# A change to a kernel

A Trainium2 kernel in raw Bass. Each change is traced through the code before it is run; then its result is given, and at the end why.

## The inputs

From the reference program:

~~~python
D_MODEL = 1024
BATCH = 1
SEQ = 256
DEPTH = 1
DEC_BATCH = 8
DEC_SEQ = 1
PAST_LEN = 2048
PAGE_SIZE = 128
D_MIX = D_MODEL
CONV_CH = D_MIX // 2
CONV_WIDTH = 31
GDN_HEADS = 4
GDN_DK = 128
GDN_DV = 128
GDN_QK = GDN_HEADS * GDN_DK
GDN_V = GDN_HEADS * GDN_DV
QKV_CH = 2 * GDN_QK + GDN_V
SHORT_CONV = 4
GDN_CHUNK = 64
N_MEM = 256
X_HEADS = 4
X_HEAD_DIM = D_MODEL // X_HEADS
N_EXPERTS = 32
TOP_K = 4
D_EXPERT = D_MODEL
SWIGLU_LIMIT = 7.0
SWIGLU_ALPHA = 1.702
NORM_EPS = 1e-6
OFF_QKV = 2 * CONV_CH
OFF_Z = OFF_QKV + QKV_CH
OFF_A = OFF_Z + GDN_V
OFF_B = OFF_A + GDN_HEADS
P_IN = OFF_B + GDN_HEADS
kernel_name = 'hymba_conformer_gdn_moe_step'
~~~

The reference program's inputs, by name, type and shape:

~~~text
x_prompt: float32 [1, 256, 1024]
mem_prompt: float32 [1, 256, 1024]
x_sample: float32 [8, 1, 1024]
state_conformer_conv: float32 [1, 8, 30, 512]
state_gdn_conv: float32 [1, 8, 3, 1536]
state_gdn: float32 [1, 8, 4, 128, 128]
cache_mem_k: float32 [1, 8, 256, 4, 256]
cache_mem_v: float32 [1, 8, 256, 4, 256]
w_in: float32 [1, 1024, 3080]
b_glu: float32 [1, 1024]
w_dw: float32 [1, 31, 512]
b_dw: float32 [1, 512]
ln_g: float32 [1, 512]
ln_b: float32 [1, 512]
w_sc: float32 [1, 4, 1536]
a_log: float32 [1, 4]
dt_bias: float32 [1, 4]
g_onorm: float32 [1, 128]
w_out: float32 [1, 1024, 1024]
g_mix: float32 [1, 1024]
g_xattn: float32 [1, 1024]
g_mem: float32 [1, 1024]
w_xq: float32 [1, 1024, 1024]
w_mk: float32 [1, 1024, 1024]
w_mv: float32 [1, 1024, 1024]
w_xo: float32 [1, 1024, 1024]
g_moe: float32 [1, 1024]
w_router: float32 [1, 1024, 32]
b_router: float32 [1, 32]
w_gu: float32 [1, 32, 1024, 2048]
b_gu: float32 [1, 32, 2048]
w_dn: float32 [1, 32, 1024, 1024]
b_dn: float32 [1, 32, 1024]
g_final: float32 [1024]
~~~

## The kernel

This version passes the check below. Parts that the changes do not touch are left out, as marked.

~~~python
import math
from contextlib import ExitStack
import concourse.bass as bass
from concourse import mybir
ALU = mybir.AluOpType
ACT = mybir.ActivationFunctionType
AX = mybir.AxisListType
F32 = mybir.dt.float32
I32 = mybir.dt.int32
U32 = mybir.dt.uint32
P = 128
def pre_moe_jobs(levels, sample_groups):
# ... lines 13 to 54 left out
def bass_hymba_step(nc, a, outs):
    (x_prompt, mem_prompt, x_sample, st_conf, st_short, st_gdn, cache_k, cache_v, w_in, b_glu, w_dw, b_dw,
     ln_g, ln_b, w_sc, a_log, dt_bias, g_onorm, w_out, g_mix, g_xattn, g_mem, w_xq, w_mk, w_mv, w_xo, g_moe,
     w_router, b_router, w_gu, b_gu, w_dn, b_dn, g_final) = a
    (y_prompt, y_sample, o_conf_p, o_short_p, o_gdn_p, o_mem_k, o_mem_v, o_conf_s, o_short_s, o_gdn_s) = outs
    TP = x_prompt.shape[1]
    TS = x_sample.shape[0]
    T = TP + TS
    D = x_prompt.shape[2]
    KT = D // P
    NT = TP // P
    H = st_gdn.shape[2]
    BH = TS * H
    E = w_gu.shape[1]
# ... lines 69 to 73 left out
    CF = w_dw.shape[2] // P
# ... lines 75 to 78 left out
    SLOTS = 64
    RANKED = SLOTS - x_sample.shape[0]
# ... lines 81 to 85 left out
    ROWS = [(0, 0, P), (1, P, P), (2, TP, TS)]
    with ExitStack() as ctx:
        def sb(name, shape, dt=F32):
            t = ctx.enter_context(nc.sbuf_tensor(name, shape, dt))
            return t[tuple(slice(None) for _ in shape)]
        sems = {}
        def sem(name):
# ... lines 93 to 114 stand in the diff
        def drained(ins, key):
            ins.then_inc(sem(f"drained{job(key) % 8}"), 1)
        def wait_filled(eng, *key):
            eng.wait_ge(sem(f"filled{job(key) % 8}"), uses(key))
        def wait_drained(eng, *key):
            eng.wait_ge(sem(f"drained{job(key) % 8}"), uses(key))
# ... lines 121 to 124 left out
        def carve(base, at, n, dims=None, **sizes):
            v = base[:, at:at + n]
            return v.rearrange(dims, **sizes) if dims else v
        ident = sb("ident", [P, P])
# ... lines 129 to 131 left out
        iota = sb("iota", [P, 2 * SLOTS])
        par = sb("par", [P, 2, P])
        xT = sb("xT", [P, KT, T])
        hT = sb("hT", [P, KT, T])
        mix = sb("mix", [P, KT, T])
        rn = sb("rn", [P, 2, T])
        folded = sb("folded", [P, T])
        fold = sb("fold", [P, E])
        sig = sb("sig", [P, 2, T])
        wab = sb("wab", [P, KT, E])
        iota_s = wab.rearrange("p k n -> p (k n)")[:, 0:2 * SLOTS]
        own_slot = wab.rearrange("p k n -> p (k n)")[:, 2 * SLOTS:2 * SLOTS + E]
        wr = sb("wr", [P, KT, E])
        br_bc = sb("br_bc", [P, E])
        small = sb("small", [P, 512])
        eps_t = sb("eps_t", [P, 4])
        inv_len = carve(region_m, 0, 2 * H * T, "p (f t) -> p f t", f=2 * H)
        x_tok = carve(region_m, 0, 3 * D, "p (t d) -> p t d", t=3)
        xn_tok = carve(region_m, 3 * D, 3 * D, "p (t d) -> p t d", t=3)
# ... lines 151 to 159 left out
        mix_sq = mix
        def tiles(base, at):
            return [carve(base, at + c * 512, 512, "p (h n) -> p h n", h=H) for c in range(NT)]
# ... lines 163 to 173 left out
        memT = carve(region_m, 0, KT * NMEM, "p (c t) -> p c t", c=KT)
        mkT = carve(region_m, 2048, KT * NMEM, "p (c t) -> p c t", c=KT)
        mem_tok = carve(region_p, 3204, 2 * D, "p (t d) -> p t d", t=2)
        mk_tok = carve(region_m, 4096, 2 * D, "p (t d) -> p t d", t=2)
        mv_tok = carve(region_m, 6144, 2 * D, "p (t d) -> p t d", t=2)
        qT = carve(region_p, 0, KT * T, "p (c t) -> p c t", c=KT)
        oT = carve(region_p, 2112, KT * T, "p (c t) -> p c t", c=KT)
        probs = carve(region_p, 4224, 2048, "p (t h m) -> p t h m", t=NT, h=XH)
# ... lines 182 to 187 left out
        k_pad = rn[:, 0, 0:P].rearrange("p (j r) -> p j r", j=4)
        v_pad = rn[:, 0, P:2 * P].rearrange("p (j r) -> p j r", j=4)
        k_row = rn[:, 1, 0:P]
        qk_s = rn[:, 1, P:P + 64].rearrange("p (m f j) -> p m f j", m=2, f=2 * H)
        v_s = rn[:, 1, P + 64:P + 64 + BH]
        s_prod = [carve(region_p, 2112 + 512 * m, 512) for m in range(2)]
        v_blocks = carve(region_p, 5252, 8 * P, "p (r n) -> p r n", r=8)
        s_pr = mix[0:BH, 0, 0:NMEM]
        q_s = mix[0:TS, 2:6, :].rearrange("p a b -> p (a b)")[:, 0:D]
        s_attn_rows = mix[:, 2:4, :].rearrange("p a b -> p (a b)")[:, 0:512]
        s_pT = mix[:, 6:8, :].rearrange("p a b -> p (a b)")[:, 0:2 * TS * BH].rearrange("p (m b c) -> p m b c", m=2, b=TS)
# ... lines 199 to 204 stand in the diff
        lg_rep = carve(region_p, 3200, 3 * (E + 4), "p (t e) -> p t e", t=3)
        top8 = carve(region_p, 3328, 24, "p (t e) -> p t e", t=3)
        key8 = carve(region_p, 3360, 24, "p (t e) -> p t e", t=3)
        mask = carve(region_p, 3392, 3 * E, "p (t e) -> p t e", t=3)
        gate = carve(region_p, 3488, 3 * E, "p (t e) -> p t e", t=3)
        posm = carve(region_p, 3584, 3 * E, "p (t e) -> p t e", t=3)
# ... lines 211 to 213 left out
        sel = carve(region_p, 4000, 3 * SLOTS, "p (t s) -> p t s", t=3)
        gsel = carve(region_p, 4192, 3 * P, "p (t s) -> p t s", t=3)
        scat = carve(region_p, 4576, T)
        one_hot = carve(region_p, 4840, SLOTS)
# ... lines 218 to 221 left out
        act_rows = carve(region_p, 6952, 512)
        y_rows = carve(region_p, 7464, 512)
        hg = carve(region_p, 7976, 512, "p (c m) -> p c m", c=4)
        act_t = carve(region_p, 8488, 512, "p (c m) -> p c m", c=4)
        bias_sb = carve(region_p, 9000, D)
# ... lines 227 to 229 left out
        q_scratch = nc.dram_tensor("q_scratch", (TS, D), F32, kind="Internal").ap()
        PR = {}
        at = 0
        for name, n in (("mix", 8), ("xattn", 8), ("mem", 8), ("moe", 8), ("b_glu", 8),
# ... lines 234 to 242 left out
        ab = small[:, 0:24].rearrange("p (t n) -> p t n", t=3)
        dtb = small[:, 24:28]
        alog = small[:, 28:32]
        ealog = small[:, 32:36]
        tt_ = small[:, 36:48].rearrange("p (t n) -> p t n", t=3)
        ta = small[:, 48:60].rearrange("p (t n) -> p t n", t=3)
        g_log = small[:, 60:72].rearrange("p (t n) -> p t n", t=3)
        beta = small[:, 72:84].rearrange("p (t n) -> p t n", t=3)
        eb = small[:, 84:96].rearrange("p (t n) -> p t n", t=3)
        gs = small[:, 96:120]
        ge = small[:, 120:144]
        bg = small[:, 144:152]
        s_rhs = small[:, 160:224]
        s_eg = small[:, 224:256]
        s_beta = small[:, 256:288]
        s_kq = small[:, 288:320]
        s_r = small[:, 320:352]
        s_v = small[:, 352:384]
        s_o = small[:, 384:416]
        nmx = small[:, 416:424]
        ssum = small[:, 424:432]
        srec = small[:, 432:440]
        smx = small[:, 440:444]
        x_ss = small[:, 444:447]
        x_rs = small[:, 448:451]
        m_ss = small[:, 452:454]
# ... lines 269 to 277 stand in the diff
        GROUPS = [("qkv", w_in, 1024), ("qkv", w_in, 1536), ("qkv", w_in, 2048), ("z", w_in, 2560),
                  ("glu_b", w_in, 512), ("glu_a", w_in, 0), ("mk", w_mk, 0), ("mk", w_mk, 512),
                  ("mv", w_mv, 0), ("w_out", w_out, 0), ("w_out", w_out, 512), ("xq", w_xq, 0), ("xq", w_xq, 512),
                  ("mv", w_mv, 512), ("xo", w_xo, 0), ("xo", w_xo, 512)]
        LAST = [("qkv", 3), ("qkv", 7), ("qkv", 11), ("z", 3), ("glu_b", 3), ("glu_a", 3), ("mk", 1), ("mk", 3),
                ("mv", 1), ("w_out", 3), ("w_out", 7), ("xq", 3), ("xq", 7), ("mv", 3), ("xo", 3), ("xo", 7)]
        def wslot(g):
            return ring[:, 2 * (g % 4):2 * (g % 4) + 2, :].rearrange("p s n -> p (s n)").rearrange(
                "p (k n) -> p k n", k=KT)
        block = ctx.enter_context(nc.Block())
        PIECES = 6
        NSLOT = 8
        UNROLL = 4
# ... lines 291 to 294 left out
        EXTRA = NSLOT
        extra = [v.rearrange("p a b -> p (a b)")[:, 0:2 * D] for v in (hT, mix)]
# ... lines 297 to 302 left out
        def gu_rows(j, v):
            return extra[v] if j == EXTRA else piece_slot(j)[:, 2 * v * D:2 * (v + 1) * D]
# ... lines 305 to 309 left out
        def _(sp):
# ... lines 311 to 313 left out
            def load_kv(i):
# ... lines 315 to 328 left out
                src = (cache_k if i < TS else cache_v)[0, i % TS].rearrange("(t p) h d -> p t (h d)", p=P)
                sp.dma_start(kv[i % NKV], src).then_inc(sem(f"kv{i % NKV}"), 16)
            def param(row0, n, src):
                sp.dma_start(rows[row0:row0 + n, 0, :], src).then_inc(sem("param_in"), 16)
            for g, (_, w, c0) in enumerate(GROUPS):
# ... lines 334 to 344 left out
                if g == 7:
# ... lines 346 to 350 left out
                    for c in range(NT):
# ... lines 352 to 374 left out
            src = piece_src(EXTRA // PIECES, EXTRA % PIECES)
            for v in range(2):
                sp.dma_start(extra[v], src[:, 2 * v * D:2 * (v + 1) * D]).then_inc(sem(f"piece{EXTRA}"), 16)
# ... lines 378 to 383 left out
            with sp.Fori(1, nq) as q:
                e0 = (q * UNROLL) % E
                for n in range(PIECES * UNROLL):
                    j = slot_of(n, False)
                    sp.wait_ge(sem("piece_used"), PIECES * UNROLL * q + (n - NSLOT + 1))
# ... lines 389 to 400 stand in the diff
            pool.memset(ident[:, :], 0.0)
            pool.memset(tri[:, :], 1.0)
            pool.memset(tri_strict[:, :], 1.0)
            pool.memset(masks, 0.0)
            pool.memset(eps_t[:, 0:1], EPS)
            pool.memset(eps_t[:, 1:2], -0.5 * math.log(P))
            pool.memset(eps_t[:, 2:3], 1.0)
            pool.memset(eps_t[:, 3:4], -0.5 * math.log(XD))
            pool.memset(wab[:, :, 2 * H:E], 0.0)
            pool.iota(iota[:, :], [[0, 2], [1, SLOTS]], 1, 0, allow_small_or_imprecise_dtypes=True).then_inc(
                sem("const0"), 1)
            pool.wait_ge(sem("const0"), 1)
            pool.memset(iota[:, :].rearrange("p (u s) -> p u s", u=2)[:, :, RANKED:SLOTS], -1e6)
            pool.affine_select(out=ident[:, :], in_=ident[:, :], compare_op=ALU.not_equal, fill=1.0, base=0,
# ... lines 415 to 420 left out
            for j in range(4):
                ins = pool.tensor_copy(pick[:, j, :, :].rearrange("p k h -> p (k h)"), ident[:, 33 * j:33 * j + 29:4])
# ... lines 423 to 439 left out
            pool.iota(iota_s, [[0, 2], [1, SLOTS]], 1, 0, allow_small_or_imprecise_dtypes=True).then_inc(
# ... lines 441 to 460 left out
            for t in range(2):
                for hf in range(2):
                    wait_drained(pool, "mk", 2 * hf + t)
# ... lines 464 to 467 left out
            for b in range(TS):
                if b >= 4:
                    pool.wait_ge(sem("k_used"), b - 3)
                pool.dma_start(q_bc[:, b % 4, :], q_scratch[b:b + 1, :].to_broadcast([P, D])).then_inc(
# ... lines 472 to 478 left out
            pool.dma_start(bias_sb[0:E, :], b_gu[0, :, 0:D]).then_inc(sem("biases_in"), 16)
            pool.dma_start(bias_sb[E:2 * E, :], b_gu[0, :, D:2 * D]).then_inc(sem("biases_in"), 16)
# ... lines 481 to 483 left out
        def _(pe):
# ... lines 485 to 516 left out
            def fold_rows(key, src, n):
                open_bank(pe, key)
                wait_drained(pe, src)
                pe.wait_ge(sem("fold"), 1)
# ... lines 521 to 530 left out
            for key in sorted(JOB, key=JOB.get):
# ... lines 532 to 568 left out
                elif kind == "qkv":
                    project(key, key[1] // 4, key[1] % 4, hT, T, lambda k: wait_drained(pe, "xn_t", k))
# ... lines 571 to 585 left out
                elif kind in ("decay_row", "beta_row"):
                    c = key[1]
                    src = (inv_x if kind == "decay_row" else inv_t)[c]
# ... lines 589 to 695 left out
                elif kind in ("s_krow", "s_vrow"):
                    open_bank(pe, key)
                    pe.wait_ge(sem("k_pad" if kind == "s_krow" else "v_pad"), 1)
                    src = k_pad if kind == "s_krow" else v_pad
# ... lines 700 to 894 left out
                elif kind == "h_tok":
                    t, hf = divmod(key[1], 2)
                    _, r0, m = ROWS[t]
# ... lines 898 to 924 left out
            def turn(n, dst_bank, s):
                for c in range(4):
                    ins = pe.transpose(bank[dst_bank][:, c * P:(c + 1) * P], n[:, c * P:(c + 1) * P], ident[:, :])
                ins.then_inc(sem(s), 1)
# ... lines 929 to 932 left out
            def turn_gates(i, n=6):
                pe.wait_ge(sem("gsel_ready"), i + 1)
                for t, r0, m in ROWS:
                    ins = pe.transpose(bank[n][:, r0:r0 + m], gsel[0:m, t, :], ident[0:m, 0:m])
                ins.then_inc(sem("scat_t"), 1)
# ... lines 938 to 942 left out
            def scatter(i, part):
# ... lines 944 to 946 left out
                for n in range(4 * part, 4 * part + 4):
# ... lines 948 to 951 left out
                    if n >= 4:
                        pe.wait_ge(sem("scat_added"), 8 * i + (n - 2))
                    pe.matmul(bank[SCATTER_BANKS[n % 4]][:, 0:T], y_rows[u * SLOTS:(u + 1) * SLOTS, c * P:(c + 1) * P],
                              scat[u * SLOTS:(u + 1) * SLOTS, :], start=True, stop=True).then_inc(
                        sem("scattered"), 1)
            gather(0, 2)
            stay_busy(bank[4], 3, 1)
            turn_gathered(0)
            stay_busy(bank[4], 3, 1)
            pe.wait_ge(sem("biases_in"), 16 * 3)
            def place_free(i):
                pe.wait_ge(sem("gu_read"), i + 1)
                pe.wait_ge(sem("scat_added"), 8 * i + 1)
                pe.wait_ge(sem("hg_ready"), i + 2)
            def weights(q, u, first, s, stop=False):
# ... lines 967 to 969 left out
                for v in range(2):
                    x_k = hg[:, 2 * (s % 2) + v, (s // 2) * SLOTS:(s // 2 + 1) * SLOTS]
                    w = gu_rows(j, v)
                    for g in range(2):
                        ins = halves(g, x_k, w[:, g * D:g * D + 512], w[:, g * D + 512:(g + 1) * D],
# ... lines 975 to 981 left out
            def second_weights(q, u, first, pieces=(4, 5)):
                pe.wait_ge(sem("act_t_ready"), UNROLL * q + u + 1)
                for s in pieces:
# ... lines 985 to 988 left out
                    for v in range(4):
                        ins = halves(5, act_t[:, v, (s - 4) * SLOTS:(s - 3) * SLOTS],
                                     w[:, v * D:v * D + 512], w[:, v * D + 512:(v + 1) * D],
                                     False, s == 5 and v == 3)
                    ins.then_inc(sem("piece_used"), 1)
            def item(q, u, first):
# ... lines 995 to 1000 left out
                turn_gates(i)
# ... lines 1002 to 1005 left out
                turn(act_rows, 4, "act_turned")
# ... lines 1007 to 1014 left out
                    item(q, u, False)
            for u in range(UNROLL - 1):
                item(last_quad, u, False)
            u = UNROLL - 1
            last = last_quad * UNROLL + u
# ... lines 1020 to 1040 stand in the diff
            weights(last_quad, u, False, 3, True)
            add_bias(1, 1, False, True).then_inc(sem("gu_done"), 1)
            pe.wait_ge(sem("scat_sb"), last + 1)
            scatter_rows(0, False)
# ... lines 1045 to 1064 stand in the diff
                act.dma_start(dst, src).then_inc(sem(s), 16)
            load(rows[PR["mix"]:PR["mix"] + 8, 0, :], g_mix[0].rearrange("(c p) -> c p", p=P), "gmix_in")
            load(short_rows, st_short[0].rearrange("b j c -> (b j) c"), "short_in")
            load(dtb, dt_bias[0:1, :].to_broadcast([P, H]), "ab_par")
            load(alog, a_log[0:1, :].to_broadcast([P, H]), "ab_par")
            load(wab[:, :, 0:2 * H], w_in[0, :, 3072:3080].rearrange("(k p) n -> p k n", p=P), "wab_in")
            chain = [0]
            def link(ins):
                chain[0] += 1
                ins.then_inc(sem("act_step"), 1)
                act.wait_ge(sem("act_step"), chain[0])
            def ln_exp_table():
                act.preload_act_table_set("natural_log_exp_and_others")
            def inv_root(key, width, scale):
                wait_filled(act, *key)
                link(act.activation(rn[:, 1, 0:width], ps(key)[:, 0:width], ACT.Ln, bias=eps_t[:, 0:1], scale=scale))
                drained(act.activation(rn[:, 0, 0:width], rn[:, 1, 0:width], ACT.Exp, scale=-0.5), key)
                wait_drained(act, *key)
            def gain_and_square(kind, d, gain, sq, h_sem, sq_sem):
                wait_drained(act, kind, d)
                act.mul(hT[:, d, :], xT[:, d, :], pcol(gain, d)).then_inc(sem(h_sem), 1)
                act.activation(sq[:, d * T:(d + 1) * T], xT[:, d, :], ACT.Square).then_inc(sem(sq_sem), 1)
            def token_roots(key, n, dst, s, bias):
                wait_filled(act, *key)
                link(act.activation(dst[0:n, :], ps(key)[0:n, 0:6:2], ACT.Ln, bias=eps_t[0:n, 0:1], scale=1.0 / D))
                drained(act.activation(dst[0:n, :], dst[0:n, :], ACT.Exp, scale=-0.5, bias=bias), key)
# ... lines 1091 to 1093 left out
            act.activation(xn_tok[:, 0, :], x_tok[:, 0, :], ACT.Square, accum_out=x_ss[:, 0:1]).then_inc(
# ... lines 1095 to 1097 left out
            link(act.activation(x_rs, x_ss, ACT.Ln, bias=eps_t[:, 0:1], scale=1.0 / D))
            act.activation(x_rs, x_rs, ACT.Exp, scale=-0.5).then_inc(sem("x_rs"), 1)
            act.wait_ge(sem("x_rs"), 1)
            act.mul(xn_tok[:, 1, :], x_tok[:, 1, :], x_rs[:, 1:2]).then_inc(sem("xn1"), 1)
            wait_drained(act, "gmix")
            for c in range(1, 8, 2):
                wait_filled(act, "xn_t", c)
                drained(act.mul(hT[:, c, :], ps(("xn_t", c))[:, 0:T], pcol("mix", c)), ("xn_t", c))
# ... lines 1106 to 1108 left out
            load(br_bc, b_router[0:1, :].to_broadcast([P, E]), "wr_in")
            def softplus_parts():
# ... lines 1111 to 1113 left out
                link(act.activation(ta, ta, ACT.Exp, scale=-1.0))
                link(act.activation(ta, ta, ACT.Ln, bias=eps_t[:, 2:3]))
                link(act.activation(ealog, alog, ACT.Exp))
                act.activation(eb, ab[:, :, 4:8], ACT.Exp, scale=-1.0).then_inc(sem("softplus"), 1)
# ... lines 1118 to 1123 left out
            for f in range(QF):
# ... lines 1125 to 1128 left out
                if 1 <= f <= 8:
                    wait_filled(act, "x_t", f - 1)
                    drained(act.copy(xT[:, f - 1, :], ps(("x_t", f - 1))[:, 0:T]), ("x_t", f - 1))
# ... lines 1132 to 1146 left out
            for f in range(2 * H):
                act.wait_ge(sem("qkv_silu"), f + 1)
                act.activation(mix_sq[:, f, :], qkv[:, f, :], ACT.Square).then_inc(sem("qk_sq"), 1)
            ln_exp_table()
            act.wait_ge(sem("gs"), 1)
            act.activation(ge, gs, ACT.Exp).then_inc(sem("ge"), 1)
            for c in range(NT):
# ... lines 1154 to 1156 left out
                drained(act.activation(decay[c], decay[c], ACT.Exp), ("decay_row", c))
# ... lines 1158 to 1161 left out
            for f in (4, 5, 6, 7, 0, 1, 2, 3):
                wait_filled(act, "l2", f)
                drained(act.activation(inv_len[:, f, :], ps(("l2", f))[:, 0:T], ACT.Ln, bias=eps_t[:, 0:1]), ("l2", f))
            for n in (1, 0):
# ... lines 1166 to 1168 left out
                act.activation(v, v, ACT.Exp, scale=-0.5, bias=0.0 if n else eps_t[:, 1:2]).then_inc(
# ... lines 1170 to 1173 left out
            def glu_gate(i):
# ... lines 1175 to 1177 left out
                drained(act.activation(sig[:, i % 2, :], ps(("glu_b", i))[:, 0:T], ACT.Sigmoid,
                                       bias=pcol("b_glu", CF + i)), ("glu_b", i))
            order = sorted(JOB, key=JOB.get)
            for key in order[JOB[("inv_t", 0, 0)]:JOB[("mk", 0)]]:
# ... lines 1182 to 1204 left out
                elif key[0] == "w_neg":
                    wait_filled(act, "w_neg")
                    drained(act.mul(w_neg.rearrange("p h n -> p (h n)"), ps(("w_neg",))[:, :], -1.0), ("w_neg",))
# ... lines 1208 to 1211 left out
                elif key[0] == "mem_t":
                    c = key[1]
                    wait_filled(act, "mem_t", c)
                    drained(act.mul(memT[:, c, :], ps(("mem_t", c))[:, 0:NMEM], pcol("mem", c)), ("mem_t", c))
# ... lines 1216 to 1221 left out
            for j in range(4):
                hf, t = divmod(j, 2)
                wait_filled(act, "mk", j)
                drained(act.mul(mk_tok[:, t, hf * 512:(hf + 1) * 512], ps(("mk", j))[:, :], m_rs[:, t:t + 1]),
                        ("mk", j))
            wait_drained(act, "s_rd")
            for h in range(H):
                wait_drained(act, "o_t", 1)
                act.activation(mix[:, h, :], mix[:, H + h, :], ACT.Square).then_inc(sem("o_sq"), 1)
            for h in range(H):
                wait_filled(act, "o_norm", h)
                drained(act.activation(mix[:, h, :], ps(("o_norm", h))[:, 0:T], ACT.Ln, bias=eps_t[:, 0:1],
                                       scale=1.0 / P), ("o_norm", h))
            for h in range(H):
                wait_drained(act, "o_norm", h)
            act.activation(mix[:, 0:H, :], mix[:, 0:H, :], ACT.Exp, scale=-0.5).then_inc(sem("o_inv_root"), 1)
            def mv_copy(j):
                hf, t = divmod(j, 2)
                wait_filled(act, "mv", j)
                drained(act.mul(mv_tok[:, t, hf * 512:(hf + 1) * 512], ps(("mv", j))[:, :], m_rs[:, t:t + 1]),
# ... lines 1242 to 1247 left out
            act.activation(glu[:, :, 0:T], conv, ACT.Square).then_inc(sem("ln_sq"), 1)
# ... lines 1249 to 1253 left out
            for f in range(CF):
                act.activation(mix[:, f, :], conv[:, f, :], ACT.Silu, scale=pcol("ln_g", f),
                               bias=pcol("ln_b", f)).then_inc(sem("mix_conv"), 1)
# ... lines 1257 to 1270 left out
            for t in range(2):
                for hp in range(2):
                    act.wait_ge(sem("neg_max"), 2 * t + hp + 1)
                    for u in range(2):
                        h = 2 * hp + u
                        ins = act.activation(probs[:, t, h, :], ps(("score", t, hp))[:, u * NMEM:(u + 1) * NMEM],
                                             ACT.Exp, scale=x2_rs[:, t:t + 1], bias=nmx[:, 4 * t + h:4 * t + h + 1],
                                             accum_out=ssum[:, 4 * t + h:4 * t + h + 1])
# ... lines 1279 to 1282 left out
            act.activation(s_pr, ps(("s_score_t",))[0:BH, 0:NMEM], ACT.Exp, bias=smx[0:BH, 0:1],
                           accum_out=smx[0:BH, 1:2]).then_inc(sem("s_exp"), 1)
# ... lines 1285 to 1298 left out
            link(act.activation(x3_rs[:, 0:2], ps(("moe_norm",))[:, 0:4:2], ACT.Ln, bias=eps_t[:, 0:1], scale=1.0 / D))
            link(act.activation(x3_rs[0:TS, 2:3], ps(("moe_norm",))[0:TS, 4:5], ACT.Ln, bias=eps_t[0:TS, 0:1],
                                scale=1.0 / D))
            act.activation(x3_rs[:, 0:2], x3_rs[:, 0:2], ACT.Exp, scale=-0.5)
            drained(act.activation(x3_rs[0:TS, 2:3], x3_rs[0:TS, 2:3], ACT.Exp, scale=-0.5), ("moe_norm",))
            wait_drained(act, "moe_norm")
            for i in range(6):
                t, hf = divmod(i, 2)
                m = ROWS[t][2]
                wait_filled(act, "h_tok", i)
                drained(act.mul(h_tok[0:m, t, hf * 512:(hf + 1) * 512].rearrange("p (s v q) -> p s v q", s=2, v=2),
                                ps(("h_tok", i))[0:m, :].rearrange("p (s q v) -> p s v q", s=2, v=2),
                                x3_rs[0:m, t:t + 1]), ("h_tok", i))
                if i == 3:
                    act.wait_ge(sem("top8"), 1)
                    for t2 in range(3):
                        act.activation(gate[:, t2, :], lg[:, t2, 0:E], ACT.Exp, bias=neg_top[:, t2:t2 + 1]).then_inc(
                            sem("gate_exp"), 1)
            def scatter_matrix(i, n):
                act.wait_ge(sem("scat_t"), i + 1)
                act.copy(scat, bank[n][:, 0:T]).then_inc(sem("scat_sb"), 1)
            def gathered_rows(i):
                act.wait_ge(sem("gathered"), i + 1)
                act.copy(hg_rows, bank[2][:, :]).then_inc(sem("hg_rows_ready"), 1)
            def gathered_columns(i, n):
                act.wait_ge(sem("hg_t"), i + 1)
                act.copy(hg.rearrange("p c (u s) -> p (c u) s", u=2)[:, :, 0:n],
                         bank[3][:, :].rearrange("p (c s) -> p c s", s=SLOTS)[:, :, 0:n]).then_inc(sem("hg_ready"), 1)
            act.preload_act_table(ACT.Sigmoid)
            gathered_rows(0)
            gathered_columns(0, SLOTS)
            act.wait_ge(sem("routed"), 3)
            last = act.value_load(last_item_i[0:1, 0:1], min_val=E - 1, max_val=5 * E - 1)
            def sigmoid(i):
                act.wait_ge(sem("glu_clipped"), i + 1)
                act.activation(sg, xg, ACT.Sigmoid, scale=1.702).then_inc(sem("sigmoid"), 1)
            def act_columns(i, n):
                act.wait_ge(sem("act_turned"), i + 1)
                act.copy(act_t.rearrange("p c m -> p (c m)"), bank[n][:, :]).then_inc(sem("act_t_ready"), 1)
            with act.Fori(0, last) as i:
                scatter_matrix(i, 6)
                sigmoid(i)
                gathered_rows(i + 1)
                gathered_columns(i + 1, RANKED)
# ... lines 1343 to 1380 stand in the diff
            def link(ins):
                chain[0] += 1
                ins.then_inc(sem("dve_step"), 1)
                dve.wait_ge(sem("dve_step"), chain[0])
            def add_squares(sq, k, s):
                dve.wait_ge(sem(f"{s}_sq"), k + 1)
                ins = dve.tensor_tensor(sq[:, 0:T], sq[:, 0:T], sq[:, k * T:(k + 1) * T], ALU.add)
                if k < KT - 1:
# ... lines 1389 to 1396 left out
            dve.tensor_tensor_reduce(xn_tok[0:TS, 2, :], x_tok[0:TS, 2, :], x_tok[0:TS, 2, :], 1.0, 0.0, ALU.mult,
                                     ALU.add, x_ss[0:TS, 2:3]).then_inc(sem("x_ss"), 1)
            dve.wait_ge(sem("x1_in"), 16)
            dve.tensor_tensor_reduce(xn_tok[:, 1, :], x_tok[:, 1, :], x_tok[:, 1, :], 1.0, 0.0, ALU.mult, ALU.add,
                                     x_ss[:, 1:2]).then_inc(sem("x_ss"), 1)
            dve.memset(rn[:, 0, 0:2 * P], 0.0).then_inc(sem("pad_zero"), 1)
# ... lines 1403 to 1413 left out
            for c in range(0, 8, 2):
                wait_filled(dve, "xn_t", c)
                drained(dve.tensor_scalar(hT[:, c, :], ps(("xn_t", c))[:, 0:T], pcol("mix", c), None, ALU.mult),
# ... lines 1417 to 1419 left out
            dve.tensor_reduce(fold, ident[:, :].rearrange("p (c n) -> p n c", n=E), AX.X, ALU.add).then_inc(
                sem("fold"), 1)
# ... lines 1422 to 1426 left out
            def decay_inputs():
# ... lines 1428 to 1434 left out
                dve.tensor_tensor(tt_, ab[:, :, 0:4], dtb.unsqueeze(1).to_broadcast([P, 3, H]), ALU.add).then_inc(
                    sem("dt_sum"), 1)
            def conv_short(f):
                wait_drained(dve, "qkv", f)
                for j in range(SC):
                    w = pcol("w_sc", j * QF + f)
                    src = u_raw[:, f, j:j + TP]
                    if j == 0:
                        link(dve.tensor_scalar(qkv[:, f, 0:TP], src, w, None, ALU.mult))
                        link(dve.tensor_scalar(qkv[:, f, TP:T], short_hist[:, f, :, 0], w, None, ALU.mult))
                    elif j < HS:
                        link(dve.scalar_tensor_tensor(out=qkv[:, f, TP:T], in0=short_hist[:, f, :, j], scalar=w,
                                                      in1=qkv[:, f, TP:T], op0=ALU.mult, op1=ALU.add))
                    else:
                        link(dve.scalar_tensor_tensor(out=qkv[:, f, TP:T], in0=u_raw[:, f, HS + TP:HS + T], scalar=w,
                                                      in1=qkv[:, f, TP:T], op0=ALU.mult, op1=ALU.add))
                    if j:
                        ins = dve.scalar_tensor_tensor(out=qkv[:, f, 0:TP], in0=src, scalar=w, in1=qkv[:, f, 0:TP],
                                                       op0=ALU.mult, op1=ALU.add)
# ... lines 1454 to 1472 left out
            for c in range(NT):
                dve.tensor_tensor(inv_x[c], tri[:, :].unsqueeze(1).to_broadcast([P, H, P]),
                                  g_log[:, c, :].unsqueeze(2).to_broadcast([P, H, P]), ALU.mult).then_inc(
                    sem("decay_row"), 1)
            for c in range(NT):
                dve.tensor_tensor(inv_t[c], ident[:, :].unsqueeze(1).to_broadcast([P, H, P]),
                                  beta[:, c, :].unsqueeze(2).to_broadcast([P, H, P]), ALU.mult).then_inc(
# ... lines 1480 to 1525 left out
            def conv_some(n):
                for f, j in conv_steps[:n]:
                    dve.wait_ge(sem("dve_step"), conv_mark[f])
                    src = glu[:, f, j:j + TP]
# ... lines 1530 to 1546 left out
                    else:
                        dve.tensor_scalar(sample, sample, pcol("b_dw", f), None, ALU.add).then_inc(
# ... lines 1549 to 1555 left out
            for key in order[JOB[("inv_t", 0, 0)]:JOB[("w_neg",)]]:
# ... lines 1557 to 1559 left out
                if key == ("inv_x", 2, 0):
                    dve.tensor_tensor(s_kq.rearrange("p (b h) -> p h b", b=TS), qkv[:, 0:H, TP:T],
                                      qkv[:, H:2 * H, TP:T], ALU.mult).then_inc(sem("s_kq"), 1)
# ... lines 1563 to 1589 left out
                elif key[0] == "inv_d":
                    lv, c = key[1:]
                    wait_filled(dve, *key)
                    drained(dve.copy_predicated(inv_u[c], masks[:, lv, :].bitcast(U32).unsqueeze(1).to_broadcast(
# ... lines 1594 to 1620 left out
            drained(dve.tensor_tensor(mix[:, H:2 * H, TP:T], s_o.rearrange("p (b h) -> p h b", b=TS),
                                      s_kq.rearrange("p (b h) -> p h b", b=TS), ALU.add), ("s_rd",))
            def o_rows(c):
                wait_filled(dve, "o_t", c)
                drained(dve.tensor_copy(mix[:, H:2 * H, c * P:(c + 1) * P], by_head(("o_t", c))), ("o_t", c))
# ... lines 1626 to 1629 left out
            drained(dve.tensor_tensor(v_blocks, ps(("s_vrow",))[:, 0:P].unsqueeze(1).to_broadcast([P, 8, P]),
# ... lines 1631 to 1653 left out
            dve.scalar_tensor_tensor(out=mix[:, H:2 * H, :], in0=mix[:, H:2 * H, :], scalar=pcol("onorm", 0),
                                     in1=mix[:, 0:H, :], op0=ALU.mult, op1=ALU.mult).then_inc(sem("o_scaled"), 1)
            dve.wait_ge(sem("o_scaled"), 1)
            wait_filled(dve, "ln_mean")
            for f in range(CF):
                ins = dve.scalar_tensor_tensor(out=conv[:, f, :], in0=ps(("ln_mean",))[:, 0:T],
                                               scalar=-1.0 / (CF * P), in1=conv[:, f, :], op0=ALU.mult, op1=ALU.add)
            drained(ins, ("ln_mean",))
            wait_drained(dve, "ln_var")
            dve.tensor_tensor(conv, conv, rn[:, 0, :].unsqueeze(1).to_broadcast([P, CF, T]), ALU.mult).then_inc(
                sem("ln_scaled"), 1)
            dve.wait_ge(sem("z_silu"), 1)
            dve.tensor_tensor(mix[:, H:2 * H, :], mix[:, H:2 * H, :], zg, ALU.mult).then_inc(sem("mix_gdn"), 1)
            def add_to_x(kind, d):
                wait_filled(dve, kind, d)
                drained(dve.tensor_tensor(xT[:, d, :], xT[:, d, :], ps((kind, d))[:, 0:T], ALU.add), (kind, d))
# ... lines 1670 to 1675 left out
            for b in range(TS):
                dve.wait_ge(sem(f"kv{b % NKV}"), 16 * (b // NKV + 1))
                dve.wait_ge(sem(f"q_bc{b % 4}"), 16 * (b // 4 + 1))
                for m in range(2):
                    for h in range(XH):
                        kb = kv[b % NKV][:, m, h * XD:(h + 1) * XD]
                        ins = dve.tensor_tensor_reduce(kb, kb, q_bc[:, b % 4, h * XD:(h + 1) * XD], 1.0, 0.0,
                                                       ALU.mult, ALU.add, s_sc[:, m, b * XH + h:b * XH + h + 1])
# ... lines 1684 to 1716 left out
            def attn_rows(d):
                wait_filled(dve, "attn", d)
                drained(dve.tensor_copy(oT[:, d, 0:TP], ps(("attn", d))[:, 0:TP]), ("attn", d))
# ... lines 1720 to 1723 left out
            drained(dve.tensor_tensor(s_attn_rows, s_attn_rows, ps(("s_attn", 1))[:, :], ALU.add), ("s_attn", 1))
# ... lines 1725 to 1728 left out
            for q in range(2):
                for e in range(2):
                    h = 2 * q + e
                    ins = dve.tensor_reduce(oT[:, 2 * h:2 * h + 2, TP:T], v[:, e, :, :, q, :, h].rearrange(
                        "p u m b -> p u b m"), AX.X, ALU.add)
            drained(ins, ("s_attn_t",))
            dve.memset(y_rows, 0.0).then_inc(sem("y_ready"), 1)
            dve.memset(hg_rows, 0.0).then_inc(sem("hg_rows_ready"), 1)
# ... lines 1737 to 1742 stand in the diff
                    add_squares(x3_sq, d - 1, "x3")
            add_squares(x3_sq, 7, "x3")
            dve.memset(lg, 0.0)
            link(dve.memset(sel[:, 2, :], 0.0))
            link(dve.tensor_copy(sel[0:TS, 2, RANKED:SLOTS], ident[0:TS, 0:TS]))
# ... lines 1748 to 1751 left out
            for t, _, m in ROWS:
                ins = dve.scalar_tensor_tensor(out=lg[0:m, t, 0:E], in0=ps(("logits_t",))[0:m, t * E:(t + 1) * E],
                                               scalar=x3_rs[0:m, t:t + 1], in1=br_bc[0:m, :], op0=ALU.mult,
                                               op1=ALU.add)
# ... lines 1756 to 1769 left out
            link(dve.tensor_reduce(gsum[:, 0:3], gate, AX.X, ALU.add))
# ... lines 1771 to 1776 left out
            link(dve.scalar_tensor_tensor(out=posm[:, 0:2, :], in0=pp[:, 0:2 * E].rearrange("p (t e) -> p t e", t=2),
                                          scalar=1.0, in1=mask[:, 0:2, :], op0=ALU.add, op1=ALU.mult))
# ... lines 1779 to 1782 left out
            def select(e, i):
                for t in range(2):
                    ins = dve.tensor_scalar(sel[:, t, :], iota[:, 0:SLOTS], posm[:, t, bass.ds(e, 1)], None,
# ... lines 1786 to 1792 left out
            def add_rows(i):
                for n in range(8):
                    d = ADD_ORDER[n]
                    dve.wait_ge(sem("scattered"), 8 * i + (n + 1))
                    dve.tensor_tensor(xT[:, d, :], xT[:, d, :], bank[SCATTER_BANKS[n % 4]][:, 0:T], ALU.add).then_inc(
                        sem("scat_added"), 1)
            def expert_column(e):
                dve.tensor_copy(one_hot, fold[:, bass.ds(e, 1)].to_broadcast([P, SLOTS])).then_inc(sem("one_hot"), 1)
            select(0, 0)
            expert_column(0)
            link(dve.tensor_scalar(posm[:, :, E - 1], posm[:, :, E - 1], float(RANKED), None, ALU.add))
            wait_drained(dve, "position")
            link(dve.tensor_scalar(cmax[:, 1:2], cmax[:, 0:1], float(RANKED), 1.0, ALU.is_gt, ALU.add))
            for b in range(2, 5):
                link(dve.scalar_tensor_tensor(out=cmax[:, b:b + 1],
                                              in0=cmax[:, 0:1], scalar=float(RANKED * b), in1=cmax[:, b - 1:b],
                                              op0=ALU.is_gt, op1=ALU.add))
            dve.tensor_scalar(n_quads_i[:, :], cmax[:, 4:5], float(E // UNROLL), None, ALU.mult).then_inc(
                sem("routed"), 1)
            for dst, n in ((last_quad_i, E // UNROLL), (last_item_i, E)):
                dve.tensor_scalar(dst[:, :], cmax[:, 4:5], float(n), -1.0, ALU.mult, ALU.add).then_inc(
                    sem("routed"), 1)
            def activate(i):
                dve.wait_ge(sem("gu_done"), i + 1)
                dve.tensor_scalar(xg, bank[0][:, :], 7.0, None, ALU.min).then_inc(sem("glu_clipped"), 1)
                dve.tensor_scalar(xl, bank[1][:, :], 7.0, -7.0, ALU.min, ALU.max).then_inc(sem("gu_read"), 1)
                dve.wait_ge(sem("gu_read"), i + 2)
                dve.wait_ge(sem("glu_clipped"), i + 1)
                dve.scalar_tensor_tensor(out=xl, in0=xl, scalar=1.0, in1=xg, op0=ALU.add,
# ... lines 1822 to 1824 left out
                dve.tensor_tensor(act_rows.rearrange("p (v q) -> p q v", v=4), xl.rearrange("p (q v) -> p q v", v=4),
                                  sg.rearrange("p (q v) -> p q v", v=4), ALU.mult).then_inc(sem("act_ready"), 1)
            dve.wait_ge(sem("routed"), 3)
            last = dve.value_load(last_item_i[0:1, 0:1], min_val=E - 1, max_val=5 * E - 1)
            with dve.Fori(0, last) as i:
# ... lines 1830 to 1833 left out
                dve.tensor_scalar(posm[:, :, bass.ds(prev, 1)], posm[:, :, bass.ds(prev, 1)], -float(RANKED), None,
                                  ALU.add).then_inc(sem("pos_moved"), 1)
                dve.wait_ge(sem("pos_moved"), i + 1)
                dve.wait_ge(sem("gathered"), i + 1)
                select(nxt, i + 1)
# ... lines 1839 to 1867 stand in the diff
        "w_gu", "b_gu", "w_dn", "b_dn", "g_final"]
_OUTS = [(1, 256, 1024), (8, 1, 1024), (1, 1, 30, 512), (1, 1, 3, 1536), (1, 1, 4, 128, 128), (1, 1, 256, 4, 256),
         (1, 1, 256, 4, 256), (1, 8, 30, 512), (1, 8, 3, 1536), (1, 8, 4, 128, 128)]
def kernel(**inputs):
    import numpy as _np
    import concourse.bacc as _bacc
# ... lines 1874 to 1881 left out
    outs = [nc.dram_tensor(f"out_{i}", s, _mybir.dt.float32, kind="ExternalOutput").ap()
            for i, s in enumerate(_OUTS)]
# ... lines 1884 to 1886 left out
~~~

## The check

Each version is built for the chip and then run in the instruction-level simulator with its race detector on. The run must end, and the outputs must be finite and agree with the reference within bounds. A version can fail by a data race, a semaphore race, a deadlock, NaN or inf, wrong values, a read of memory that it has not written, or a refusal by the build. The simulator fills memory that was never written with NaN and refuses most reads of bytes that still belong to an earlier tile.

## Change 1, to the kernel above

~~~diff
--- before.py
+++ after.py
@@ -93,22 +93,20 @@
             if name not in sems:
                 sems[name] = ctx.enter_context(nc.semaphore(name))
             return sems[name]
-        bank = [ctx.enter_context(nc.psum_tensor(f"bank{i}", [P, 512], F32)) for i in range(8)]
+        banks = ctx.enter_context(nc.psum_tensor("banks", [P, 8 * 512], F32))
+        bank = [banks[:, 512 * i:512 * (i + 1)] for i in range(8)]
         JOB = {key: n for n, key in enumerate(pre_moe_jobs(LEVELS, NG))}
         N_PRE = len(JOB)
-        TAIL = {("y_t", i): b for i, b in enumerate((2, 3, 7, 4, 6, 0))}
         def job(key):
-            return (N_PRE + (-N_PRE) % 8 + TAIL[key]) if key in TAIL else JOB[key]
+            return JOB[key]
         def ps(key):
             return bank[job(key) % 8]
         def open_bank(pe, key):
             n = job(key)
-            if key not in TAIL and n >= 8:
+            if n >= 8:
                 pe.wait_ge(sem(f"drained{n % 8}"), n // 8)
         def uses(key):
             n = job(key)
-            if key in TAIL:
-                return sum(1 for m in range(N_PRE) if m % 8 == n % 8) + 1
             return n // 8 + 1
         def filled(ins, key):
             ins.then_inc(sem(f"filled{job(key) % 8}"), 1)
@@ -199,6 +197,13 @@
         x2_sq = carve(region_p, 2112, KT * T)
         x3_sq = carve(region_p, 0, KT * T)
         g_bc = mix.rearrange("p a b -> p (a b)")[:, 0:D]
+        final = [banks[:, 1024:2048], banks[:, 3072:4096]]
+        final_s = banks[:, 0:256]
+        g_s = mix.rearrange("p a b -> p (a b)")[:, D:D + 256]
+        xs_pad = rn.rearrange("p a b -> p (a b)")[:, 0:256].rearrange("p (d b) -> p d b", d=KT)
+        ys = sig.rearrange("p a b -> p (a b)")[:, 0:256]
+        sq_s = sig.rearrange("p a b -> p (a b)")[:, 256:512]
+        sq_p = hT.rearrange("p a b -> p (a b)")
         h_tok = carve(region_p, 0, 3 * D, "p (t d) -> p t d", t=3)
         y_out = carve(region_p, 0, 3 * D, "p (t d) -> p t d", t=3)
         lg = carve(region_p, 3072, 3 * (E + 4), "p (t e) -> p t e", t=3)
@@ -269,9 +274,8 @@
         m_rs = small[:, 454:456]
         x2_rs = small[:, 456:459]
         x3_rs = small[:, 460:463]
-        f_ss = small[:, 464:470]
-        f_sum = small[:, 470:473]
-        f_rs = small[:, 474:477]
+        f_ss = small[:, 464:467]
+        f_rs = small[:, 468:471]
         pick = small[:, 480:512].rearrange("p (j k h) -> p j k h", j=4, k=2)
         def cols(w, c0):
             return w[0, :, c0:c0 + 512].rearrange("(k p) n -> p k n", p=P)
@@ -389,12 +393,19 @@
                     sp.dma_start(piece_slot(j), piece_src(e0 + n // PIECES, n % PIECES)).then_inc(sem(f"piece{j}"), 16)
             sp.wait_ge(sem("piece_used"), EXTRA + 1)
             sp.dma_start(g_bc, g_final.rearrange("(o n) -> o n", o=1).to_broadcast([P, D])).then_inc(sem("g_bc_in"), 16)
-            for t, r0, m in ROWS:
-                wait_drained(sp, "y_t", 2 * t)
-                wait_drained(sp, "y_t", 2 * t + 1)
-                dst = y_prompt[0, r0:r0 + P, :] if t < 2 else y_sample[:, 0, :]
-                sp.dma_start(dst, y_out[0:m, t, :]).then_inc(sem("y_stored"), 16)
-            sp.wait_ge(sem("y_stored"), 16 * 3)
+            for j in range(4):
+                src = g_final.rearrange("(o f j c) -> j o f c", o=1, f=2, j=4)[j].to_broadcast([32, 2, P])
+                sp.dma_start(g_s[32 * j:32 * (j + 1), :].rearrange("p (f c) -> p f c", f=2), src).then_inc(
+                    sem("g_bc_in"), 16)
+            sp.wait_ge(sem("ys_out"), 1)
+            for j in range(4):
+                dst = y_sample[:, 0, :].rearrange("b (f j c) -> j b f c", f=2, j=4)[j]
+                sp.dma_start(dst, ys[32 * j:32 * j + TS, :].rearrange("p (f c) -> p f c", f=2)).then_inc(
+                    sem("y_stored"), 16)
+            for t, r0, m in ROWS[0:NT]:
+                sp.wait_ge(sem("y_rows_out"), t + 1)
+                sp.dma_start(y_prompt[0, r0:r0 + P, :], y_out[:, t, :]).then_inc(sem("y_stored"), 16)
+            sp.wait_ge(sem("y_stored"), 16 * (NT + 4))
         @block.gpsimd
         def _(pool):
             pool.memset(ones[:, :], 1.0).then_inc(sem("ones_set"), 1)
@@ -1020,21 +1031,34 @@
             def residual_rows(t, hf):
                 _, r0, m = ROWS[t]
                 for k in range(4):
-                    pe.matmul(ps(("y_t", 2 * t + hf))[0:m, k * P:(k + 1) * P], xT[:, 4 * hf + k, r0:r0 + m],
+                    pe.matmul(final[t][:, hf * 512 + k * P:hf * 512 + (k + 1) * P], xT[:, 4 * hf + k, r0:r0 + P],
                               ident[:, :], start=(k == 0), stop=False)
+            def residual_sample():
+                pe.wait_ge(sem("xs_pad"), 1)
+                for hf in range(2):
+                    for j in range(4):
+                        pe.matmul(final_s[32 * j:32 * (j + 1), hf * P:(hf + 1) * P], xs_pad[:, 4 * hf + j, :],
+                                  ident[:, :], start=(hf == 0), stop=False)
             def scatter_rows(t, stop):
                 _, r0, m = ROWS[t]
                 for hf in range(2):
-                    key = ("y_t", 2 * t + hf)
-                    ins = pe.matmul(ps(key)[0:m, :], scat[hf * SLOTS:(hf + 1) * SLOTS, r0:r0 + m],
+                    ins = pe.matmul(final[t][:, hf * 512:(hf + 1) * 512], scat[hf * SLOTS:(hf + 1) * SLOTS, r0:r0 + P],
                                     y_rows[hf * SLOTS:(hf + 1) * SLOTS, :], start=False, stop=stop)
-                    if stop:
-                        filled(ins, key)
+                if stop:
+                    ins.then_inc(sem("final_rows"), 1)
+            def scatter_sample(stop):
+                for hf in range(2):
+                    for j in range(4):
+                        ins = pe.matmul(final_s[32 * j:32 * j + TS, hf * P:(hf + 1) * P],
+                                        scat[hf * SLOTS:(hf + 1) * SLOTS, TP:T],
+                                        y_rows[hf * SLOTS:(hf + 1) * SLOTS, j * P:(j + 1) * P], start=False, stop=stop)
+                if stop:
+                    ins.then_inc(sem("final_rows"), 1)
             place_free(last)
             weights(last_quad, u, False, 0)
             weights(last_quad, u, False, 1)
             weights(last_quad, u, False, 2)
-            turn_gates(last)
+            turn_gates(last, 4)
             for hf in range(2):
                 residual_rows(0, hf)
             biases(last, False)
@@ -1045,20 +1069,25 @@
             for hf in range(2):
                 residual_rows(1, hf)
             scatter_rows(1, False)
-            residual_rows(2, 0)
             pe.wait_ge(sem("glu_clipped"), last + 1)
             pe.wait_ge(sem("gu_read"), last + 2)
+            residual_sample()
+            scatter_sample(False)
             pe.wait_ge(sem("act_ready"), last + 1)
-            turn(act_rows, 1, "act_turned")
-            residual_rows(2, 1)
-            scatter_rows(2, False)
+            turn(act_rows, 4, "act_turned")
             second_weights(last_quad, u, False, (4,))
             turn_gates(last + 1, 1)
             second_weights(last_quad, u, False, (5,))
             pe.wait_ge(sem("scat_sb"), last + 2)
             pe.wait_ge(sem("y_ready"), last + 2)
-            for t in range(3):
-                scatter_rows(t, True)
+            scatter_rows(0, True)
+            scatter_sample(True)
+            scatter_rows(1, True)
+            pe.wait_ge(sem("sq_s"), 1)
+            for j in range(4):
+                ins = pe.matmul(bank[4][32 * j:32 * (j + 1), 0:2], fold[:, 0:32], f_ss[:, 2:3].to_broadcast([P, 2]),
+                                start=True, stop=True)
+            ins.then_inc(sem("fold_s"), 1)
         @block.scalar
         def _(act):
             def load(dst, src, s):
@@ -1343,38 +1372,28 @@
                 act_columns(i, 4)
                 act.wait_ge(sem("piece_used"), PIECES * i + PIECES)
                 act.copy(y_rows, bank[5][:, :]).then_inc(sem("y_ready"), 1)
-            scatter_matrix(last, 6)
+            scatter_matrix(last, 4)
             sigmoid(last)
             ln_exp_table()
-            act_columns(last, 1)
+            act_columns(last, 4)
             scatter_matrix(last + 1, 1)
             act.wait_ge(sem("piece_used"), PIECES * last + PIECES)
             act.copy(y_rows, bank[5][:, :]).then_inc(sem("y_ready"), 1)
-            def final_root(t):
-                m = ROWS[t][2]
-                act.wait_ge(sem("f_sum"), t + 1)
-                link(act.activation(f_rs[0:m, t:t + 1], f_sum[0:m, t:t + 1], ACT.Ln, bias=eps_t[0:m, 0:1],
-                                    scale=1.0 / D))
-                act.activation(f_rs[0:m, t:t + 1], f_rs[0:m, t:t + 1], ACT.Exp, scale=-0.5).then_inc(sem("f_rs"), 1)
-            def final_squares(t, hf):
-                m = ROWS[t][2]
-                i = 2 * t + hf
-                wait_filled(act, "y_t", i)
-                if i < 4:
-                    squared = hT.rearrange("p a b -> p (a b)")[0:m, i * 512:(i + 1) * 512]
-                else:
-                    squared = (rn, sig)[i - 4].rearrange("p a b -> p (a b)")[0:m, 0:512]
-                act.activation(squared, ps(("y_t", i))[0:m, :],
-                               ACT.Square, accum_out=f_ss[0:m, i:i + 1]).then_inc(sem("f_ss"), 1)
-            final_squares(0, 0)
-            final_squares(0, 1)
-            final_squares(1, 0)
-            final_root(0)
-            final_squares(1, 1)
-            final_squares(2, 0)
-            final_root(1)
-            final_squares(2, 1)
-            final_root(2)
+            def final_root(src, t):
+                link(act.activation(f_rs[:, t:t + 1], src, ACT.Ln, bias=eps_t[:, 0:1], scale=1.0 / D))
+                act.activation(f_rs[:, t:t + 1], f_rs[:, t:t + 1], ACT.Exp, scale=-0.5).then_inc(sem("f_rs"), 1)
+            for t in range(NT):
+                act.wait_ge(sem("final_rows"), 1 + 2 * t)
+                link(act.activation(sq_p[:, t * D:(t + 1) * D], final[t], ACT.Square, accum_out=f_ss[:, t:t + 1]))
+                final_root(f_ss[:, t:t + 1], t)
+                if t == 0:
+                    act.wait_ge(sem("final_rows"), 2)
+                    act.activation(sq_s, final_s, ACT.Square, accum_out=f_ss[:, 2:3]).then_inc(sem("sq_s"), 1)
+            act.wait_ge(sem("fold_s"), 1)
+            final_root(bank[4][:, 0:1], 2)
+            act.wait_ge(sem("xs_pad"), 2)
+            act.wait_ge(sem("f_rs"), 3)
+            act.mul(ys, ys, f_rs[:, 2:3]).then_inc(sem("ys_out"), 1)
         @block.vector
         def _(dve):
             chain = [0]
@@ -1737,6 +1756,7 @@
             dve.memset(hg, 0.0).then_inc(sem("hg_ready"), 1)
             dve.memset(xl, 0.0).then_inc(sem("gu_read"), 1)
             dve.memset(act_t, 0.0).then_inc(sem("scat_added"), 1)
+            dve.memset(xs_pad, 0.0)
             for d in range(8):
                 add_to_x("xo", d)
                 if d >= 2:
@@ -1839,29 +1859,19 @@
                 activate(i)
                 expert_column(nxt)
                 add_rows(i)
+            dve.wait_ge(sem("scat_added"), 8 * last + 1)
+            dve.tensor_copy(xs_pad[:, :, 0:TS], xT[:, :, TP:T]).then_inc(sem("xs_pad"), 1)
             select_gates(E - 2, last)
             activate(last)
             select_gates(E - 1, last + 1)
-            dve.wait_ge(sem("g_bc_in"), 16)
-            def final_sum(t):
-                m = ROWS[t][2]
-                dve.wait_ge(sem("f_ss"), 2 * t + 2)
-                dve.tensor_tensor(f_sum[0:m, t:t + 1], f_ss[0:m, 2 * t:2 * t + 1], f_ss[0:m, 2 * t + 1:2 * t + 2],
-                                  ALU.add).then_inc(sem("f_sum"), 1)
-            def final_rows(t):
-                m = ROWS[t][2]
+            dve.wait_ge(sem("g_bc_in"), 80)
+            for t in range(NT):
                 dve.wait_ge(sem("f_rs"), t + 1)
-                for hf in range(2):
-                    key = ("y_t", 2 * t + hf)
-                    drained(dve.scalar_tensor_tensor(out=y_out[0:m, t, hf * 512:(hf + 1) * 512], in0=ps(key)[0:m, :],
-                                                     scalar=f_rs[0:m, t:t + 1], in1=g_bc[0:m, hf * 512:(hf + 1) * 512],
-                                                     op0=ALU.mult, op1=ALU.mult), key)
-            final_sum(0)
-            final_rows(0)
-            final_sum(1)
-            final_rows(1)
-            final_sum(2)
-            final_rows(2)
+                dve.scalar_tensor_tensor(out=y_out[:, t, :], in0=final[t], scalar=f_rs[:, t:t + 1], in1=g_bc,
+                                         op0=ALU.mult, op1=ALU.mult).then_inc(sem("y_rows_out"), 1)
+                if t == 0:
+                    dve.wait_ge(sem("sq_s"), 1)
+                    dve.tensor_tensor(ys, final_s, g_s, ALU.mult).then_inc(sem("xs_pad"), 1)
 _INS = ["x_prompt", "mem_prompt", "x_sample", "state_conformer_conv", "state_gdn_conv", "state_gdn", "cache_mem_k",
         "cache_mem_v", "w_in", "b_glu", "w_dw", "b_dw", "ln_g", "ln_b", "w_sc", "a_log", "dt_bias", "g_onorm",
         "w_out", "g_mix", "g_xattn", "g_mem", "w_xq", "w_mk", "w_mv", "w_xo", "g_moe", "w_router", "b_router",
~~~

### Trace

**Step 1. Hunks in order.**
- PSUM: one tensor `banks` [128, 4096] replaces eight. `bank[i]` is a 512-column slice. `TAIL` is removed.
- New names:
  - `final` = banks 2,3 and banks 6,7; `final_s` = bank 0, columns 0..255.
  - `g_s` = mix 1024..1279; `xs_pad` = rn 0..255.
  - `ys` and `sq_s` = sig 0..255 and 256..511; `sq_p` = hT.
- `small`: `f_ss` 464..466, `f_rs` 468..470.
- SP: four `g_s` loads, four `ys` stores, two `y_out` stores.
- PE: sample rows packed into quadrants of bank 0. `turn_gates(last)` goes to bank 4, act turn to bank 4, fold matmuls to bank 4.
- ACT: whole-row squares, roots, `ys` scaling.
- DVE: memset and fill of `xs_pad`, final products.

**Step 2. PSUM space and old keys.** 4096 × 4 = 16 KiB per partition, exactly the eight banks used before. Every printed user of a `y_t` key is replaced: `residual_rows`, `scatter_rows`, `final_squares`, `final_rows` and the SP waits. `small` 464..470 stays below `pick` at 480.

**Step 3. Are banks 2, 3, 6 and 7 free for the residuals?** `place_free(last)` waits for `hg_ready` at last+2. The memset gives 1 and the calls for 0..last give last+1, so `gathered_columns(last)` has read bank 3. `gathered_rows(last)` precedes it on ACT and has read bank 2. The wait `scat_added >= 8*last+1` counts one memset and all 8·last adds, so the scatter banks are drained, whichever they are. Bank 6 also held the gates of item last-1. Item code is partly left out, but `turn_gates(last)` used to overwrite that same bank here, and `residual_rows(1)` comes after `pe.wait_ge(sem("scat_sb"), last + 1)`, which postdates that read on ACT.

**Step 4. Bank 4.** First writer: `turn_gates(last, 4)`. The earlier reader, `act_columns(last-1, 4)`, signals `act_t_ready`, which `second_weights` of item last-1 needed. Second writer: `turn(act_rows, 4, ...)`, after `scat_sb` last+1, hence after `scatter_matrix(last, 4)`. Third: the fold matmuls, after `second_weights` waited for `act_t_ready` = last+1. Each reuse has its reader finished.

**Step 5. Banks 0 and 1.** `residual_sample` follows `glu_clipped` last+1, raised by the DVE read of bank 0. `turn_gates(last + 1, 1)` follows `gu_read` last+2: memset 1 plus last+1 reads of bank 1. Both closed.

**Step 6. Written bits in bank 0.** For hf=0, j=0..3, `start=(hf == 0)` clears the bits of quadrant j over the whole bank and writes columns 0..127. For hf=1 the bits of columns 128..255 are clear, so the matmul overwrites. Quadrants are independent, so j=3 does not disturb j=0. `scatter_sample` then adds on 8 rows of each quadrant with the bits set. All 128 partitions × 256 columns are written, because each residual has 32 output rows.

**Step 7. `xs_pad` bytes.** 8·32 = 256 floats of rn. Rows 0..7 of each 32 come from `tensor_copy(xs_pad[:, :, 0:TS], ...)`; the rest come from the memset. The memset has no increment, but the copy behind it on strict-FIFO VectorE does, with many linked steps between. Does something use `rn[:, 0]` after the memset? Printed uses are the k/v pads and `inv_root`, consumed by `ln_scaled` earlier on DVE. Lines between are left out; no printed later use exists. The copy waits for 8·last+1, covering the last add.

**Step 8. Index map.** Output row 32j+b, column f·128+c. The residual takes chunk 4f+j, so d = f·512 + j·128 + c. The scatter takes y_rows half f, columns j·128+c: the same d. `g_s` and the store both use "(f j c)" with f=2, j=4, c=128: the same d. The broadcast from [1,2,128] to [32,2,128] fits.

**Step 9. Row tiles in bank 0.** `scatter_sample` reads rows 0..63 for hf=0 and rows 64..127 for hf=1, and both write bank 0. For j=0 the pair is columns 0..127 and 128..255 of quadrant 0, with three matmuls between and no semaphore. The Trainium skill's PSUM page says that TensorE writes from different row tiles of one tiling mode into one bank × quadrant can collide. The old `scatter_rows` kept the halves in separate banks. This is a real silicon hazard. TensorE matmuls also start and complete in program order, and the bytes are disjoint within each call. Across the two calls, the `scat_sb` and `y_ready` waits intervene. Whether the race detector models row-tile overlap inside one engine is not shown. It remains a risk.

**Step 10. Overwrites of `scat` and `y_rows`.** `scatter_matrix(last + 1, 1)` needs the second gate turn, issued after `scatter_sample(False)`; matmuls complete in order. The `y_rows` copy needs the last `piece_used`, also later. Both old values have been consumed.

**Step 11. `final_rows`.** Increments in order: rows 0 → 1, sample → 2, rows 1 → 3. ACT waits for 1, 2, 3, and each number has one meaning because all come from PE in order.

**Step 12. ACT/DVE bank sharing.** DVE reads banks 2,3 after `f_rs` 1, behind the ACT square of them; banks 6,7 after `f_rs` 2. DVE reads bank 0 after `sq_s` 1. Meanwhile ACT works in banks 0, then 6,7, then 4. No simultaneous pair on one bank. A read spanning two banks is legal on trn2, and each DVE instruction has only one PSUM tensor input.

**Step 13. Fold.** `fold[p, n]` is 1 where p mod 32 = n. `fold[:, 0:32]` against `f_ss[:, 2:3]` sums the four partials of row n; each quadrant gets its copy with `start=True`. Padding rows give ln(eps), finite. `f_ss` is ordered by `sq_s`, and bank 4 by `fold_s`.

**Step 14. End waits.** `xs_pad` goes 1 (copy), 2 (`ys`); `f_rs` reaches 3; ACT then scales `ys`. `g_bc_in`: 5 × 16 = 80. `y_stored`: 6 × 16 = 96 = 16·(2+4). DVE needs `sq_s`, which ACT issues without needing DVE's final products; SP blocks nobody by waiting for `ys_out` first. No cycle. `g_s` and `g_bc` loads both follow `piece_used` EXTRA+1, after mix's weight piece is consumed.

**Step 15. Weighing.** Values, counts and bank reuse all close. The riskiest new access is the packed sample scatter into bank 0: the printed order is only PE's in-order matmul stream, while its earlier DVE reader is closed by `pe.wait_ge(sem("glu_clipped"), last + 1)`. If the detector covers row-tile overlap, the failure would be a bank conflict; otherwise nothing found stops the run. The forecast is a pass, with that reservation.

Verdict before the run: it passes the check (chance of passing: 62 in 100).

### Result

The version failed with a data race.

~~~text
PsumBankConflict: PSUM bank conflict (core 0): PE WRITE(banks) and the earlier PE WRITE(banks) both use PSUM bank 0, partitions 0-31, and nothing orders them: the earlier instruction is PE instruction #3507 and engine PE is only synchronized with PE instructions through #3486. PSUM collision: two Tensor Engine matmuls from different row tiles (stationary operands at SBUF partitions 0 and 64, tiling mode 64x32) write the same PSUM bank quadrant (partitions 0-7 and 0-7) without ordering. The PE array runs different row tiles of one tiling mode concurrently; on trn2 this is NRT error 1004 (PSUM_COLLISION) at 4 or more fp32 columns per matmul and silently wrong sums at 1-2 columns.
Prior Instruction I-3710 :  PE Matmult out=[dt.float32@banks_set:[[4096, 8], [1, 128]]] in=[dt.float32@region_p_set+7464:[[10560, 64], [1, 128]], dt.float32@region_p_set+4832:[[10560, 64], [1, 8]]] start_tensor_calc=False stop_tensor_calc=False tile_size=(64, 32) tile_position=(0, 0) 
Current Instruction I-3714 :  PE Matmult out=[dt.float32@banks_set+128:[[4096, 8], [1, 128]]] in=[dt.float32@region_p_set+683304:[[10560, 64], [1, 128]], dt.float32@region_p_set+680672:[[10560, 64], [1, 8]]] start_tensor_calc=False stop_tensor_calc=False tile_size=(64, 32) tile_position=(64, 0) 
~~~

## Why change 1 failed

Another version passed the same check. Against the failing version:

~~~diff
--- before.py
+++ after.py
@@ -198,7 +198,7 @@
         x3_sq = carve(region_p, 0, KT * T)
         g_bc = mix.rearrange("p a b -> p (a b)")[:, 0:D]
         final = [banks[:, 1024:2048], banks[:, 3072:4096]]
-        final_s = banks[:, 0:256]
+        final_s = banks[:, 0:1024].rearrange("p (f c) -> p f c", f=2)[:, :, 0:P]
         g_s = mix.rearrange("p a b -> p (a b)")[:, D:D + 256]
         xs_pad = rn.rearrange("p a b -> p (a b)")[:, 0:256].rearrange("p (d b) -> p d b", d=KT)
         ys = sig.rearrange("p a b -> p (a b)")[:, 0:256]
@@ -1037,8 +1037,8 @@
                 pe.wait_ge(sem("xs_pad"), 1)
                 for hf in range(2):
                     for j in range(4):
-                        pe.matmul(final_s[32 * j:32 * (j + 1), hf * P:(hf + 1) * P], xs_pad[:, 4 * hf + j, :],
-                                  ident[:, :], start=(hf == 0), stop=False)
+                        pe.matmul(final_s[32 * j:32 * (j + 1), hf, :], xs_pad[:, 4 * hf + j, :],
+                                  ident[:, :], start=True, stop=False)
             def scatter_rows(t, stop):
                 _, r0, m = ROWS[t]
                 for hf in range(2):
@@ -1049,7 +1049,7 @@
             def scatter_sample(stop):
                 for hf in range(2):
                     for j in range(4):
-                        ins = pe.matmul(final_s[32 * j:32 * j + TS, hf * P:(hf + 1) * P],
+                        ins = pe.matmul(final_s[32 * j:32 * j + TS, hf, :],
                                         scat[hf * SLOTS:(hf + 1) * SLOTS, TP:T],
                                         y_rows[hf * SLOTS:(hf + 1) * SLOTS, j * P:(j + 1) * P], start=False, stop=stop)
                 if stop:
@@ -1076,7 +1076,7 @@
             pe.wait_ge(sem("act_ready"), last + 1)
             turn(act_rows, 4, "act_turned")
             second_weights(last_quad, u, False, (4,))
-            turn_gates(last + 1, 1)
+            turn_gates(last + 1, 4)
             second_weights(last_quad, u, False, (5,))
             pe.wait_ge(sem("scat_sb"), last + 2)
             pe.wait_ge(sem("y_ready"), last + 2)
@@ -1376,7 +1376,7 @@
             sigmoid(last)
             ln_exp_table()
             act_columns(last, 4)
-            scatter_matrix(last + 1, 1)
+            scatter_matrix(last + 1, 4)
             act.wait_ge(sem("piece_used"), PIECES * last + PIECES)
             act.copy(y_rows, bank[5][:, :]).then_inc(sem("y_ready"), 1)
             def final_root(src, t):
@@ -1388,7 +1388,7 @@
                 final_root(f_ss[:, t:t + 1], t)
                 if t == 0:
                     act.wait_ge(sem("final_rows"), 2)
-                    act.activation(sq_s, final_s, ACT.Square, accum_out=f_ss[:, 2:3]).then_inc(sem("sq_s"), 1)
+                    act.activation(sq_s.rearrange("p (f c) -> p f c", f=2), final_s, ACT.Square, accum_out=f_ss[:, 2:3]).then_inc(sem("sq_s"), 1)
             act.wait_ge(sem("fold_s"), 1)
             final_root(bank[4][:, 0:1], 2)
             act.wait_ge(sem("xs_pad"), 2)
@@ -1871,7 +1871,8 @@
                                          op0=ALU.mult, op1=ALU.mult).then_inc(sem("y_rows_out"), 1)
                 if t == 0:
                     dve.wait_ge(sem("sq_s"), 1)
-                    dve.tensor_tensor(ys, final_s, g_s, ALU.mult).then_inc(sem("xs_pad"), 1)
+                    dve.tensor_tensor(ys.rearrange("p (f c) -> p f c", f=2), final_s,
+                                      g_s.rearrange("p (f c) -> p f c", f=2), ALU.mult).then_inc(sem("xs_pad"), 1)
 _INS = ["x_prompt", "mem_prompt", "x_sample", "state_conformer_conv", "state_gdn_conv", "state_gdn", "cache_mem_k",
         "cache_mem_v", "w_in", "b_glu", "w_dw", "b_dw", "ln_g", "ln_b", "w_sc", "a_log", "dt_bias", "g_onorm",
         "w_out", "g_mix", "g_xattn", "g_mem", "w_xq", "w_mk", "w_mv", "w_xo", "g_moe", "w_router", "b_router",
~~~

The reported pair is in `scatter_sample(False)`. For `hf=0, j=0` the stationary operand is `scat[0:64, TP:T]` (row tile 0) and the output is `banks` columns 0..127. For `hf=1, j=0` it is `scat[64:128, TP:T]` (row tile 64), with output columns 128..255. The offset difference 680672 − 4832 = 675840 = 64 × 10560 confirms the 64 partitions. Both outputs lie in bank 0, partitions 0..7. Three matmuls stand between them and no wait does.

The deciding rule is in the PSUM page and the message: different row tiles of one tiling mode run concurrently and may not write one bank × quadrant unordered, even at disjoint columns.

The older `scatter_rows` used `("y_t", 2 * t + hf)`, one bank per half. The repair does the same for the sample: `final_s` now takes 128 columns from each of banks 0 and 1, and the matmuls index `hf`. Each bank then needs its own `start=True`. Because bank 1 is now occupied, the last gate turn and `scatter_matrix(last + 1, 4)` move to bank 4; ACT and DVE take the split shape. This cures the conflict. A chip would be harmed too: at 128 columns the page gives error 1004. The failing version was not run on a chip.

The trace in hindsight. Step 9 found the exact pair and bank, named the skill's warning, and called it "a real silicon hazard". It then softened this with "TensorE matmuls also start and complete in program order, and the bytes are disjoint". Neither counts. The PSUM page says that different row tiles cannot access one bank at the same time and that software must synchronise them, and it measures the collision per bank × quadrant, not per byte. The step left open whether the detector sees the case, and step 15 turned that doubt into a pass, listing "PE's in-order matmul stream" as the only order. The facts needed were on the page: `hf * SLOTS` selects row 0 or 64, `hf * P` stays under 512 columns, and nothing waits inside the loops.

Step 6 is right that the `has_written` bits work out, but that concerns accumulation and says nothing about collisions. The bank, count and index checks of the other steps hold against the printed code, and the trace named no second fault.

To carry over. When outputs of matmuls whose operands start at different partitions (here 0 and 64, K=64) are packed into one PSUM bank, check that no two row tiles of one tiling mode write the same bank × quadrant without a wait or an explicit drain. Disjoint columns and TensorE program order do not excuse it.
